# A change to a kernel

A Trainium2 kernel in raw Bass. Each change is traced through the code before it is run; then its result is given, and at the end why.

## The inputs

From the reference program:

~~~python
D_MODEL = 1024
BATCH = 1
SEQ = 512
DEPTH = 2
DA_HEADS = 8
DA_HEAD_DIM = 64
DA_WIDTH = DA_HEADS * 2 * DA_HEAD_DIM
SSD_WIDTH = D_MODEL
SSD_HEAD_DIM = 64
SSD_HEADS = SSD_WIDTH // SSD_HEAD_DIM
SSD_GROUPS = 2
SSD_STATE = 128
SSD_CONV = 4
SSD_CHUNK = 128
SSD_CONV_DIM = SSD_WIDTH + 2 * SSD_GROUPS * SSD_STATE
SW_HEADS = 16
SW_KV_HEADS = 2
SW_GQ = SW_HEADS // SW_KV_HEADS
SW_HEAD_DIM = 64
SW_WIDTH = SW_HEADS * SW_HEAD_DIM
SW_KV_WIDTH = SW_KV_HEADS * SW_HEAD_DIM
WINDOW = 128
Q_BLOCK = 128
EPS = 1e-5
N_EVEN = (DEPTH + 1) // 2
N_ODD = DEPTH // 2
EVEN_IN = 4 * DA_WIDTH + SSD_WIDTH + SSD_CONV_DIM + SSD_HEADS
EVEN_SPLITS = [DA_WIDTH, 2 * DA_WIDTH, 3 * DA_WIDTH, 4 * DA_WIDTH,
               4 * DA_WIDTH + SSD_WIDTH, 4 * DA_WIDTH + SSD_WIDTH + SSD_CONV_DIM]
ODD_IN = 2 * SW_WIDTH + 2 * SW_KV_WIDTH
ODD_SPLITS = [SW_WIDTH, SW_WIDTH + SW_KV_WIDTH, SW_WIDTH + 2 * SW_KV_WIDTH]
DEPTH_2 = 1
HEAD_DIM = 64
SB_HEADS = 4
DSA_HEADS = 4
NSA_HEADS = 4
def setup_inputs(seed=0):
    out = dict(first_inputs(seed))
    for name, value in second_inputs(seed + 1).items():
        if name != "x":
            out[name + "_2"] = value
    return out
def setup_inputs(seed=0):
    import zlib
    import numpy as np
    out = dict(_drawn_inputs(seed))
    spreads = {}
    factors = {'conv_b_a': 2.788,
     'ssd_norm_a': 3.955,
     'lambda_q1_a': 8.0,
     'lambda_k1_a': 8.0,
     'lambda_k2_a': 2.8,
     'subln_a': 6.812,
     'norm_c': 7.126,
     'b_in_c': 4.336,
     'cmp_pos_k_2': 8.0,
     'cmp_pos_v_2': 3.475,
     'norm_mem_q_2': 8.0,
     'norm_mem_kv_2': 6.816,
     'sinks_c': 4.913,
     'norm_ffn_2': 8.0}
    for name, (base, spread) in spreads.items():
        noise = np.random.default_rng([zlib.crc32(name.encode()), seed]).standard_normal(out[name].shape)
        drawn = base * np.exp(spread * noise) if base else spread * noise
        out[name] = __import__('jax').numpy.asarray(drawn.astype(out[name].dtype))
    for name, factor in factors.items():
        out[name] = (out[name] * factor).astype(out[name].dtype)
    return out
~~~

## The kernel

This version passes the check below. Parts that the changes do not touch are left out, as marked.

~~~python
import math
from contextlib import ExitStack
import concourse.bass as bass
import numpy as np
from concourse import mybir
F32 = mybir.dt.float32
F32R = mybir.dt.float32r
ALU = mybir.AluOpType
ACT = mybir.ActivationFunctionType
AXX = mybir.AxisListType.X
P = 128
D = 1024
S = 512
NT = S // P
KD = D // P
# ... lines 16 to 27 left out
LAMBDA_INIT = 0.8 - 0.6 * math.exp(-0.3 * 0)
# ... lines 29 to 32 left out
for _n, _w in [("ident", P), ("tri_le", P), ("tri_gt", P), ("neg_ge", P), ("neg_ones", P), ("strict_neg", P),
               ("strict01", P), ("ones", P), ("alibi", S), ("sw", 2 * P), ("causal", S), ("cos", S), ("sin", S),
               ("cmp_neg", NT * 32), ("cmp01", NT * 32), ("sw_q", 8)]:
# ... lines 36 to 40 left out
for _n, _w in [("norm_a", 8), ("norm_c", 8), ("norm_mix", 8), ("norm_mem_q", 8), ("norm_mem_kv", 8),
               ("norm_ffn", 8), ("ssd_norm", 8), ("subln", 1), ("conv_w", 48), ("conv_b", 12), ("bq", 8), ("bk", 1), ("bv", 1),
               ("pos", 32), ("bg", 8), ("w2", 192)]:
    COLS[_n] = (_at, _w)
    _at += _w
N_COLS = _at
ROWS = {}
_at = 0
for _n, _w in [("dt_bias", 16), ("a_log", 16), ("d_skip", 16), ("sinks", 16), ("lq1", 64), ("lk1", 64),
               ("lq2", 64), ("lk2", 64)]:
    ROWS[_n] = (_at, _w)
# ... lines 52 to 58 stand in the diff
for _n, _c in STAGES:
    START[_n] = _at
    _at += _c
N_UNITS = _at
def build(nc, w_dram, x_dram, mem_dram, const_dram, cols_dram, rows_dram, big_dram, out_dram):
    ctx = ExitStack()
    with ctx:
# ... lines 66 to 78 left out
        LINE = 512
# ... lines 80 to 82 left out
        H_PLACE, HL_PLACE = take(KD * S, LINE), take(KD * S, LINE)
        h_hi = at("h_hi", [P, KD, S], F32R, H_PLACE)
        h_lo = at("h_lo", [P, KD, S], F32R, HL_PLACE)
        ARENA = take(26624, LINE)
        arena = at("arena", [P, 26624], F32, ARENA)
        raw = sb("raw", [P, RAW, UNIT], LINE)
        x = sb("x", [P, NT, D], LINE)
        scr = sb("scr", [P, 4096], LINE)
# ... lines 91 to 96 left out
        ps = ctx.enter_context(nc.psum_tensor("ps", [P, 8, 512], F32))
# ... lines 98 to 111 left out
        def col(name, i=0, n=1):
            a = COLS[name][0] + i
            return cols[:, a:a + n]
# ... lines 115 to 117 left out
        def part(a, shape):
# ... lines 119 to 121 left out
            v = arena[:, a:a + n]
# ... lines 123 to 125 left out
        ident = const("ident")
# ... lines 127 to 156 left out
        def cut_low(eng, u):
            eng.wait_ge(hi_ready, u + 1)
            eng.tensor_tensor(cut_lo[:, u % CUT, :], raw[:, u % RAW, :], cut_hi[:, u % CUT, :].bitcast(F32),
                              ALU.subtract).then_inc(lo_ready, 1)
# ... lines 161 to 163 left out
        def product(pe, out, left, right, start, stop):
            a = pe.matmul(out, left[0], right[0], start=start, stop=False)
            pe.matmul(out, left[0], right[1], start=False, stop=False)
            return a, pe.matmul(out, left[1], right[0], start=False, stop=stop)
# ... lines 168 to 241 left out
        class Lambda(Part):
            def act(self, act):
                act.wait_ge(lam_dots, 2)
                act.activation(small[:, 334:336], small[:, 332:334], ACT.Exp).then_inc(lam_exps, 1)
                act.activation(small[:, 336:352], row("a_log"), ACT.Exp).then_inc(lam_exps, 1)
                act.wait_ge(tables_loaded, 16)
            def dve(self, dve):
                dve.wait_ge(small_loaded, 32)
                dve.tensor_tensor(scr[:, 0:64], row("lq1"), row("lk1"), ALU.mult).then_inc(setup_chain, 1)
                dve.tensor_tensor(scr[:, 64:128], row("lq2"), row("lk2"), ALU.mult).then_inc(setup_chain, 1)
                dve.wait_ge(setup_chain, 3)
                dve.tensor_reduce(small[:, 332:333], scr[:, 0:64], AXX, ALU.add).then_inc(lam_dots, 1)
                dve.tensor_reduce(small[:, 333:334], scr[:, 64:128], AXX, ALU.add).then_inc(lam_dots, 1)
                dve.tensor_scalar(subln8, col("subln"), 0.5 * (1.0 - LAMBDA_INIT), None, ALU.mult).then_inc(sub_ready, 1)
# ... lines 256 to 266 left out
        class Norm(Part):
# ... lines 268 to 276 left out
            def act(self, act):
# ... lines 278 to 289 left out
                for k in range(KD):
                    act.wait_ge(self.turned, k + 1)
                    act.activation(h_hi[:, k, 0:self.n_tok], ps[:, k, 0:self.n_tok], ACT.Copy,
                                   scale=col(self.gain, k)).then_inc(self.out_hi, 1)
            def add_eps(self, dve, t):
                dve.wait_ge(self.squared, t + 1)
                dve.tensor_scalar(ms[:, t:t + 1], ss[:, t:t + 1], self.eps, None, ALU.add).then_inc(self.mean, 1)
# ... lines 297 to 337 left out
        class Projection(Part):
            def __init__(self, tag, stage, jobs, outs, nt=NT, banks=(0, 1, 2, 3, 4, 5, 6, 7), norm=None, low="dve", beside=None):
                self.done, self.out_act, self.out_dve = sem(tag + "_done"), sem(tag + "_out_act"), sem(tag + "_out_dve")
# ... lines 341 to 363 left out
            def emptied(self, pe, i):
                n_banks = len(self.banks)
                j = max((j for j in range(i) if self.banks[j % n_banks] == self.banks[i % n_banks]), default=-1)
                if j >= 0:
                    who = self.outs[j][0]
                    n = sum(o[0] == who for o in self.outs[:j + 1])
                    pe.wait_ge(self.out_act if who == "act" else self.out_dve, n)
# ... lines 371 to 408 left out
            def act(self, act):
                for f in range(self.n + 1):
                    if f < self.n and not self.out_first:
                        cut_high(act, self.u0 + f + 1)
                    for i, (who, what, dst, arg) in enumerate(self.outs):
# ... lines 414 to 417 left out
                        if what == "copy":
                            act.activation(dst, bank, ACT.Copy, scale=arg).then_inc(self.out_act, 1)
                        elif what == "silu":
                            act.activation(dst, bank, ACT.Silu).then_inc(self.out_act, 1)
                        elif what == "tanh":
                            act.activation(dst, bank, ACT.Tanh, scale=arg).then_inc(self.out_act, 1)
# ... lines 424 to 509 left out
        class Turn(Part):
# ... lines 511 to 520 left out
            def silus(self, act):
                self.silus_issued = True
                for k in range(self.nk):
                    act.activation(self.gate(k), self.gate(k), ACT.Silu).then_inc(self.silued, 1)
            def act(self, act):
                if self.gate and not self.silus_issued:
                    self.silus(act)
                for k in range(self.nk):
                    if self.gate:
                        act.wait_ge(self.gated, k + 1)
                        act.activation(self.dst(k)[0], self.gate(k), ACT.Copy).then_inc(self.out_hi, 1)
# ... lines 532 to 547 left out
            def pool(self, pool):
                for k in range(self.nk if self.gate else 0):
                    pool.wait_ge(self.out_hi, k + 1)
                    pool.tensor_tensor(self.dst(k)[1], self.gate(k), self.dst(k)[0].bitcast(F32),
                                       ALU.subtract).then_inc(self.out_lo, 1)
            def wait_bank(self, pe, b):
                if b < self.nk:
                    pe.wait_ge(self.gated if self.gate else self.out_lo, b + 1)
# ... lines 556 to 568 left out
        def attend(tag, units, maps=1, fill=None, squares=None, lead=None):
# ... lines 570 to 580 left out
            def pe_turns(step):
# ... lines 582 to 592 left out
            def prob(i, m):
# ... lines 594 to 602 left out
            class Attention(Part):
# ... lines 604 to 681 left out
                def dve(self, dve):
                    links = [0]
# ... lines 684 to 689 left out
                    def link(ins):
                        links[0] += 1
                        ins.then_inc(dve_chain, 1)
                        dve.wait_ge(dve_chain, links[0])
# ... lines 694 to 703 left out
                                    link(dve.tensor_tensor(stat(RDEN, i), stat(RDEN, i), u["gate"], ALU.mult))
# ... lines 705 to 743 left out
        def attend_pairs(tag, units, width, fill=None, lead=None, rest=None):
# ... lines 745 to 755 left out
            def pe_turns(step, half):
# ... lines 757 to 763 left out
            def prob(i, m):
# ... lines 765 to 774 left out
            class Pairs(Part):
# ... lines 776 to 869 left out
                def dve(self, dve):
                    links = [0]
# ... lines 872 to 877 left out
                    def link(ins):
                        links[0] += 1
                        ins.then_inc(dve_chain, 1)
                        dve.wait_ge(dve_chain, links[0])
# ... lines 882 to 890 left out
                                link(dve.tensor_tensor(stat(RDEN, i), stat(RDEN, i), u["gate"], ALU.mult))
# ... lines 892 to 940 left out
        for tok, what in ((v_tok, "copy"), (z_tok, "silu")):
# ... lines 942 to 952 left out
        fill_g = Projection("in_a3", "in_a3", [("F",)] * 8, [("dve", "gate", gT[:, j, :], 1.0) for j in range(8)],
                            banks=(2, 3), low="pool")
# ... lines 955 to 973 left out
        class GateFill(Part):
            cuts = fill_g.n
            def pe_turns(self, pe, k):
# ... lines 977 to 993 left out
        gates = GateFill()
# ... lines 995 to 1004 left out
        class DtAndScale(Part):
# ... lines 1006 to 1011 left out
            def act(self, act):
# ... lines 1013 to 1015 left out
                act.activation(nabs, nabs, ACT.Exp).then_inc(dt_exp, 1)
# ... lines 1017 to 1024 left out
            def dve(self, dve):
                v, nabs, relu = small[:, 720:784], small[:, 784:848], small[:, 848:912]
                dve.wait_ge(dt_turned, 1)
                dve.tensor_tensor(v.rearrange("p (t h) -> p t h", t=NT),
                                  ps[:, 0, 0:64].rearrange("p (t h) -> p t h", t=NT),
                                  row("dt_bias").unsqueeze(1).broadcast_to([P, NT, 16]), ALU.add).then_inc(dt_chain, 1)
# ... lines 1031 to 1039 left out
                dve.tensor_tensor(dta.rearrange("p (t h) -> p t h", t=NT), dtv.rearrange("p (t h) -> p t h", t=NT),
                                  neg_a.unsqueeze(1).broadcast_to([P, NT, 16]), ALU.mult).then_inc(dta_ready, 1)
# ... lines 1042 to 1075 left out
        class TokenMajor(Part):
# ... lines 1077 to 1106 left out
            def act(self, act):
# ... lines 1108 to 1112 left out
                act.activation(decays, ps[:, 5, 0:192], ACT.Exp).then_inc(decays_ready, 1)
# ... lines 1114 to 1165 left out
        class Chunks(Part):
# ... lines 1167 to 1216 left out
            def act(self, act):
                for i in range(8):
# ... lines 1219 to 1229 left out
                    act.activation(exps[i % 2], exps[i % 2], ACT.Exp, scale=-1.0).then_inc(segs_exp, 1)
# ... lines 1231 to 1253 left out
            def dve(self, dve):
                links = [0]
                def link(ins):
                    links[0] += 1
                    ins.then_inc(ssd_chain, 1)
                    dve.wait_ge(ssd_chain, links[0])
# ... lines 1260 to 1306 left out
        class OutA(Part):
# ... lines 1308 to 1320 left out
            def turn(self, pe, y, k, bank, turned):
# ... lines 1322 to 1386 left out
            def act(self, act):
# ... lines 1388 to 1404 left out
                for k in range(8):
# ... lines 1406 to 1408 left out
                    act.activation(yb_hi[:, k, :], ps[:, self.right[k % 4], :], ACT.Copy,
                                   scale=col("ssd_norm", k)).then_inc(self.yb_hi_out, 1)
                for v in range(5, self.n):
                    cut_high(act, self.u0 + v)
            def gate(self, dve, k):
# ... lines 1414 to 1454 left out
            def pool(self, pool):
                for k in range(8):
# ... lines 1457 to 1460 left out
                    pool.tensor_tensor(h_lo[:, k, :], gate_a[:, k, :], h_hi[:, k, :].bitcast(F32),
                                       ALU.subtract).then_inc(self.ya_lo_out, 1)
# ... lines 1463 to 1477 left out
        HALVES = (slice(0, 64), slice(64, 128))
        c_hi, c_lo, keys_c, values_turned = (sem(m) for m in ("c_hi", "c_lo", "keys_c", "values_turned"))
        queries_c = sem("queries_c")
        class Stacks:
# ... lines 1482 to 1484 left out
            def later_act(self, act, f):
# ... lines 1486 to 1492 left out
                if i == 0:
                    act.wait_ge(c_lo, 2)
                    act.wait_ge(c_hi, 2)
                    for m, r in enumerate(HALVES):
                        act.dma_start(k_his[HALVES[1 - m], m, :].bitcast(F32), k_his[r, m, :].bitcast(F32)).then_inc(keys_c, 16)
                        for to in HALVES:
                            act.dma_start(k_los[to, m, :].bitcast(F32), k_once_lo[r, :].bitcast(F32)).then_inc(keys_c, 16)
                elif 2 <= i < 10:
# ... lines 1501 to 1504 left out
                    for m, r in enumerate(HALVES):
                        act.dma_start(stack[HALVES[1 - m], m, :].bitcast(F32), lo[r, :].bitcast(F32)).then_inc(queries_c, 16)
# ... lines 1507 to 1527 left out
        fill_c = Projection("in_c2", "in_c2", [("F",)] * 8,
                            [("dve", "bias", gT[:, j, :], (col("bg", j), 1.0)) for j in range(8)],
                            banks=(6, 7), low="pool")
# ... lines 1531 to 1545 left out
        fill_c.span = len(units) + 2
# ... lines 1547 to 1550 left out
        turn_c = Turn("oc", lambda t, k: o_tok[:, t, k * P:(k + 1) * P], lambda k: (h_hi[:, k, :], h_lo[:, k, :]), 8,
                      gate=lambda k: gT[:, k, :])
# ... lines 1553 to 1665 left out
        ft = part(0, [15, S])
        tv = part(7680, [NT, 512])
        gm = part(9728, [24, S])
# ... lines 1669 to 1679 left out
        class Mixer(Part):
# ... lines 1681 to 1689 left out
            def copy_keys(self, act, j):
                act.wait_ge(rope_done, j + 1)
                for i in range(2):
                    for r in HALVES:
                        act.dma_start(ft[r, TILES[j] + i, :], key_pairs[HALVES[i], j - 6, :]).then_inc(keys_m, 16)
# ... lines 1695 to 1757 left out
            def turn(self, dve, j):
# ... lines 1759 to 1768 left out
            def dve(self, dve):
# ... lines 1770 to 1790 left out
                for t in range(NT):
                    dve.wait_ge(self.done, N_FT + t + 1)
                    dve.tensor_copy(tv[:, t, :], self.bank(N_FT + t)).then_inc(self.plain_dve, 1)
# ... lines 1794 to 1818 left out
        class StickBreaking(Part):
# ... lines 1820 to 1869 left out
            def act(self, act):
# ... lines 1871 to 1877 left out
                def exponential(h):
                    for b in range(NT):
                        act.wait_ge(sb_nabs, 4 * h + b + 1)
                        act.activation(nab[:, b, b * P:S], nab[:, b, b * P:S], ACT.Exp, scale=-1.0).then_inc(sb_exp, 1)
# ... lines 1882 to 1885 left out
                def weights(h):
                    for b in range(NT):
# ... lines 1888 to 1890 left out
                        act.activation(sb_p[:, b, b * P:S], z_bank(h, b), ACT.Exp).then_inc(sb_w, 1)
# ... lines 1892 to 1908 left out
            def dve(self, dve):
                filler = fill_m2.dve(dve)
                def softplus(h):
# ... lines 1912 to 1920 left out
                    for b in range(NT):
                        dve.wait_ge(sb_hi, 4 * h + b + 1)
                        dve.tensor_tensor(spl(spl_lo, h, b, b), nab[:, b, b * P:S], spl(spl_hi, h, b, b).bitcast(F32),
                                          ALU.subtract).then_inc(sb_sp, 1)
                for mask, name in ((ident_r, "ident"), (strict_r, "strict_neg"), (ge_r, "neg_ge"), (ones_r, "neg_ones")):
                    dve.tensor_copy(mask, const(name)).then_inc(sb_masks, 1)
                for t in range(NT):
                    dve.tensor_scalar(tv[:, t, 448:452], tv[:, t, 448:452], 1.0 / 16, None, ALU.mult)\
# ... lines 1929 to 1939 left out
                        softplus(h + 1)
                for _ in filler:
                    pass
        sel = arena[:, 25088:26624]
        sel_at = (None, 0, 256, 640)
# ... lines 1945 to 1956 stand in the diff
            return scr[:, relu_at[t][h]:relu_at[t][h] + (t + 1) * P]
        blocks = part(1024, [32, 32])
        block_hi = at("block_hi", [P, 32, 64], F32R, ARENA + 17920)
        block_lo = at("block_lo", [P, 32, 64], F32R, ARENA + 19968)
        hid_k = small[:, 848:880]
        hid_v4 = small[:, 400:528]
        kc_T = small[:, 528:560]
        vc_diag = small[:, 560:816]
        gelued = at("gelued", [64, P], F32, ARENA + 1024)[:, :]
        cm_zero, cm_diag, cm_blocks, cm_hi, cm_lo, cm_hid, cm_gelu, cm_turned, cm_hidden, cm_two, cm_out = (
            sem(m) for m in ("cm_zero", "cm_diag", "cm_blocks", "cm_hi", "cm_lo", "cm_hid", "cm_gelu", "cm_turned",
                             "cm_hidden", "cm_two", "cm_out"))
        def make_blocks(pool):
            pool.wait_ge(ix_scored, 12)
            pool.memset(blocks, 0.0).then_inc(cm_zero, 1)
            for half in (block_hi, block_lo):
                pool.memset(half[:, :, :].bitcast(F32), 0.0).then_inc(cm_zero, 1)
            pool.wait_ge(cm_zero, 3)
            src = ft[:, 10, :].rearrange("p (n j) -> p j n", j=16)
            for half in range(2):
                pool.tensor_tensor(blocks[:, half * 16:half * 16 + 16, 0:N_CMP], src[:, :, half:half + N_CMP],
                                   col("pos", half * 16, 16).unsqueeze(2).broadcast_to([P, 16, N_CMP]),
# ... lines 1979 to 1981 left out
        class Selection:
            span = 17
            costs = [w + 187 if r < P // 8 else w // 4 for w in (256, 384, 512) for r in range(P // 8 + 1)]
            def rounds(self, step):
                share = sum(self.costs) * min(step, self.span) // self.span
# ... lines 1987 to 1994 left out
            def pe(self, pe, filler):
                for t in range(1, NT):
                    w = (t + 1) * P
                    for h in range(4):
                        i = 4 * (t - 1) + h
                        hp = (h % 2) * 64
                        if i >= 6:
                            pe.wait_ge(ix_relu, i - 5)
                        elif i == 5:
                            pe.wait_ge(sb_out, 16)
                        pe.matmul(ps[:, i % 6, 0:w], ft[hp:hp + 64, 2 + h // 2, t * P:(t + 1) * P],
                                  ft[hp:hp + 64, 7, 0:w], start=True, stop=True).then_inc(ix_scored, 1)
                for _ in range(KD):
# ... lines 2008 to 2010 left out
            def act(self, act, filler):
# ... lines 2012 to 2021 left out
                for t in range(NT):
                    act.activation(tv[:, t, 452:464], tv[:, t, 452:464], ACT.Tanh, scale=0.5).then_inc(gates_done, 1)
                for j in range(10):
                    act.activation(gm[:, j, :], gm[:, j, :], ACT.Tanh, scale=0.5).then_inc(gate_m2, 1)
            def dve(self, dve, filler):
                sums = tops = 0
                next(filler)
                for t in range(1, NT):
                    w = (t + 1) * P
                    acc = const("causal")[:, S - w:S]
                    for h in range(4):
# ... lines 2033 to 2035 left out
                        dve.scalar_tensor_tensor(selected(t), relu_of(t, h), tv[:, t, 448 + h:449 + h], acc,
# ... lines 2037 to 2040 left out
                dve.tensor_scalar(tv[:, :, 452:464], tv[:, :, 452:464], 1.0, 0.5, ALU.add, ALU.mult)\
# ... lines 2042 to 2059 left out
        for j, (kt, vo) in enumerate(((8, 320), (9, 384))):
            for t in range(NT):
                w = (t + 1) * P
                for h in (0, 2):
                    units.append(dict(q=[token(ft[r, 4 + h // 2, :], t) for r in HALVES],
                                      k=[ft[r, kt, 0:w] for r in HALVES], w=w,
                                      mask=const("causal")[:, S - w:S], slope=[1.0, 1.0],
                                      v=[[tv[:, b, vo:vo + 64]] * 2 for b in range(t + 1)],
                                      out=o_abc[:, t, 512 + h * 64:512 + (h + 2) * 64],
                                      gate=tv[:, t, 453 + j + 3 * h:457 + j + 3 * h:3], add=j == 1))
# ... lines 2070 to 2090 stand in the diff
                        if q * 8 + l == 31:
# ... lines 2092 to 2111 stand in the diff
                yield
                for f in self.steps:
                    what = self.plan[f]
                    if what.startswith("gates a"):
                        next(gates_a)
                    elif what == "gates b":
                        next(gates_b)
                    elif what == "blocks high":
                        act.wait_ge(cm_blocks, 2)
                        for j, r in enumerate(HALVES):
# ... lines 2122 to 2129 stand in the diff
                        cut_high(act, self.u_cmp + int(what[-1]))
                    yield
# ... lines 2132 to 2137 stand in the diff
                    what = self.plan[f]
                    if what == "blocks low":
                        for j, r in enumerate(HALVES):
                            dve.wait_ge(cm_hi, j + 1)
                            dve.tensor_tensor(block_lo[r, :, 32 * j:32 * j + 32], blocks[r, :, :],
                                              block_hi[r, :, 32 * j:32 * j + 32].bitcast(F32), ALU.subtract)\
# ... lines 2144 to 2159 stand in the diff
                    elif what.startswith("scale"):
                        norm_kv.scale(dve, int(what[-1]))
                    yield
        for t in range(NT):
            w = (t + 1) * P
            for h in (0, 2):
                units.append(dict(q=[token(ft[r, h // 2, :], t) for r in HALVES], k=[ft[r, 6, 0:w] for r in HALVES],
                                  w=w, mask=selected(t) if t else const("causal")[:, S - w:S], slope=[1.0, 1.0],
                                  v=[[tv[:, b, 256:320]] * 2 for b in range(t + 1)],
                                  out=o_abc[:, t, 256 + h * 64:256 + (h + 2) * 64]))
                if t:
                    units[-1]["mask_ready"] = (ix_sel, t)
        other_attentions = attend_pairs("swa", units, S, fill=GatesAndBlocks(), lead=Selection())
        cs_names = ["cs_scored", "cs_chain", "cs_shifted", "cs_exp", "cs_prob", "cs_turned", "cs_pT", "cs_valued",
# ... lines 2174 to 2180 stand in the diff
        def per_row(a):
            return a.unsqueeze(2).broadcast_to([P, 16, 32])
        def per_tile(name):
            return const(name).rearrange("p (t n) -> p t n", t=NT).unsqueeze(2).broadcast_to([P, NT, 4, 32])
        class MemoryNorm(Norm):
            def square(self, act, t):
                act.wait_ge(mem_loaded, 16)
                act.wait_ge(cm_turned, 1)
# ... lines 2189 to 2193 left out
                for t in range(2):
                    pool.wait_ge(self.mean, t + 1)
                    pool.tensor_tensor(rs[:, t:t + 1], ms[:, t:t + 1], neg_half[:, 0:1], ALU.pow).then_inc(self.rooted, 1)
            def pe(self, pe):
                pe.wait_ge(self.scaled, 2)
                for k in range(KD):
# ... lines 2200 to 2206 stand in the diff
            def act(self, act):
                for k in range(KD):
                    act.wait_ge(self.turned, k + 1)
                    act.activation(h_hi[:, k, 0:self.n_tok], ps[:, k, 0:self.n_tok], ACT.Copy,
                                   scale=col(self.gain, k)).then_inc(self.out_hi, 1)
            def dve(self, dve):
                for k in range(KD):
                    dve.wait_ge(self.out_hi, k + 1)
                    dve.scalar_tensor_tensor(h_lo[:, k, 0:self.n_tok], ps[:, k, 0:self.n_tok], col(self.gain, k),
                                             h_hi[:, k, 0:self.n_tok].bitcast(F32), ALU.mult, ALU.subtract)\
# ... lines 2217 to 2219 left out
        fill_kv = Projection(
            "mem_kv", "mem_kv", [("F",)] * 2 + [("T", 256, 4)],
            [("act", "copy", mem_kT[:, 0, :], 1.0), ("dve", "copy", mem_kT[:, 1, :], 1.0),
             ("act", "copy", mem_v[:, 0, :], 1.0), ("dve", "copy", mem_v[:, 1, :], 1.0)], nt=2, banks=(0, 1, 5, 6),
            norm=norm_kv, low="pool")
        class CompressedKeys(Part):
            cuts = fill_kv.n
            def pool(self, pool):
                fill_kv.pool(pool)
            def pe(self, pe):
                filler = fill_kv.pe(pe)
# ... lines 2231 to 2244 stand in the diff
                for t in range(NT):
                    last = pe.transpose(ps[:, 4, t * P:(t + 1) * P], cs_flat[:, t * P:(t + 1) * P], ident)
                last.then_inc(cs_turned, 1)
                fill_unit()
                pe.wait_ge(cs_pT, 1)
                for t in range(NT):
                    last = pe.matmul(ps[:, 2 + t // 2, t % 2 * 256:(t % 2 + 1) * 256],
                                     cs_turned_p[:, t * P:(t + 1) * P], vc_diag, start=True, stop=True)
                    if t % 2:
                        last.then_inc(cs_valued, 1)
                for _ in filler:
# ... lines 2256 to 2263 stand in the diff
                act.activation(cs_turned_p, ps[:, 4, :], ACT.Copy).then_inc(cs_pT, 1)
# ... lines 2265 to 2291 stand in the diff
                next(filler)
                for i in range(2):
                    dve.wait_ge(cs_valued, i + 1)
                    dve.tensor_tensor(o_abc[:, 2 * i:2 * i + 2, 512:768], ps[:, 2 + i, :].rearrange("p (t d) -> p t d", t=2),
                                      o_abc[:, 2 * i:2 * i + 2, 512:768], ALU.add).then_inc(cs_out, 1)
                for _ in filler:
                    pass
        last_read[START["in_m3a"] + 1] = fill_m2.done, fill_m2.n
        last_read[START["mem_kv"] + 1] = fill_m3b.done, fill_m3b.n
# ... lines 2301 to 2307 left out
        m_sum = scr[:, 0:4096].rearrange("p (j s) -> p j s", j=8)
        m_new = part(6144, [4, S])
        class Up(Part):
            cuts, nk = 6, 8
            u0 = START["up"]
# ... lines 2313 to 2315 left out
            def pe(self, pe):
                pe.wait_ge(turn_o.out_lo, 6)
                for i in range(24):
# ... lines 2319 to 2323 left out
                    for k in range(2):
                        at_w = (2 * j + k) * P
                        a, z = product(pe, ps[:, i % 8, :], [v[:, at_w:at_w + P] for v in w],
# ... lines 2327 to 2341 left out
            def dve(self, dve):
                for i in range(24):
# ... lines 2344 to 2352 left out
                    dve.scalar_tensor_tensor(m_new[:, j, :] if br else m_sum[:, tile, :], gm[:, 8 * br + tile, :],
                                             1.0, ps[:, i % 8, :], ALU.add, ALU.mult).then_inc(up_gated, 1)
                    if i >= 20:
# ... lines 2356 to 2358 left out
                        self.low(dve, i - 20)
                for j in range(4, 8):
                    self.low(dve, j)
            def low(self, dve, j):
                dve.wait_ge(merged_hi, j + 1)
                dve.scalar_tensor_tensor(h_lo[:, j, :], m_sum[:, j, :], 0.5, h_hi[:, j, :].bitcast(F32), ALU.mult,
                                         ALU.subtract).then_inc(merged_lo, 1)
# ... lines 2366 to 2378 left out
        up = Up()
# ... lines 2380 to 2387 left out
        fill_q.span, fill_q.starts = 3, (0, KD - 1)
# ... lines 2389 to 2407 left out
        class FeedForward(Part):
# ... lines 2409 to 2436 left out
            def dve(self, dve):
                for j in range(NFF + 1):
# ... lines 2439 to 2447 left out
                    if j:
                        dve.wait_ge(self.hi, j)
                        dve.tensor_tensor(ff[1][:, j - 1, :], prod_of[:, (j - 1) % 3, :],
                                          ff[0][:, j - 1, :].bitcast(F32), ALU.subtract).then_inc(self.lo, 1)
# ... lines 2452 to 2460 left out
def tables():
# ... lines 2462 to 2466 left out
    put("ident", i == j)
# ... lines 2468 to 2486 left out
    for t in range(NT):
        ok = (n < N_CMP) & (n * 16 + 31 <= t * P + i)
        a = CONSTS["cmp_neg"][0] + t * 32
        c[:, a:a + 32] = np.where(ok, 0.0, NEG)
        a = CONSTS["cmp01"][0] + t * 32
        c[:, a:a + 32] = ok
    return c
def kernel(**inputs):
# ... lines 2495 to 2498 left out
    def feature(w):
        for j in range(w.shape[1] // P):
            stream.append(w[:, j * P:(j + 1) * P].reshape(KD, P, P).transpose(1, 0, 2).reshape(P, UNIT))
# ... lines 2502 to 2512 left out
    feature(w[:, 0:2048])
    chunk(w[:, 2048:3072], 512, 2)
    chunk(w[:, 4096:5120], 512, 2)
    feature(np.concatenate([w[:, 6656:6672], np.zeros((D, P - 16), np.float32)], 1))
    feature(w[:, 5120:6656])
    feature(w[:, 3072:4096])
    chunk(a["w_out_a"][0], 512, 2)
    w = a["w_in_c"][0]
    feature(w[:, 1024:1280])
    feature(w[:, 0:1024])
    feature(w[:, 1280:2304])
    rows_of(a["w_out_c"][0])
    w = a["w_in_2"][0]
    names = ["q_a", 256, "k_a", 256, "v_a", 256, "q_b", 256, "k_b", 64, "v_b", 64, "q_idx", 256, "k_idx", 64,
             "w_idx", 4, "q_c", 256, "k_cmp", 64, "v_cmp", 64, "k_sel", 64, "v_sel", 64, "k_win", 64, "v_win", 64,
             "g_c", 12, "g_merge", 3072]
    p, at = {}, 0
    for name, n in zip(names[::2], names[1::2]):
        p[name] = w[:, at:at + n]
        at += n
    feature(np.concatenate([p["q_b"], p["q_idx"], p["q_c"], p["k_b"], p["k_idx"], p["k_sel"], p["k_win"],
# ... lines 2534 to 2544 stand in the diff
    for half in range(2):
        for br in range(3):
            v = a["w_up_2"][0, br][:, half * 512:(half + 1) * 512].reshape(2, P, 4, P)
            stream.append(v.transpose(1, 2, 0, 3).reshape(P, UNIT))
    rows_of(a["w_out_2"][0])
    feature(a["w_mem_q_2"][0])
    rows_of(a["w_mem_o_2"][0])
    w = a["w_ffn_in_2"][0]
    for j in range(NFF):
        feature(w[:, j * P:(j + 1) * P])
        feature(w[:, FF + j * P:FF + (j + 1) * P])
# ... lines 2556 to 2583 left out
~~~

## The check

Each version is built for the chip and then run in the instruction-level simulator with its race detector on. The run must end, and the outputs must be finite and agree with the reference within bounds. A version can fail by a data race, a semaphore race, a deadlock, NaN or inf, wrong values, a read of memory that it has not written, or a refusal by the build. The simulator fills memory that was never written with NaN and refuses most reads of bytes that still belong to an earlier tile. The race detector takes semaphore waits and drains, with what follows from them, as order. Queue order serves between TensorE's matmuls and transposes, except in the row-tile case below; on another engine it does not order a compute instruction's write after an earlier compute instruction's read, whatever the distance. It also counts as data races, when nothing orders them, two engines on one PSUM bank and 32-partition quadrant, reads included; two matmuls from different row tiles of one tiling mode into one bank and quadrant; and two Pool instructions in which different Q7 cores both read or both write the same 16 partitions, the cores being counted from each operand's start partition. A wait on an engine's compute instruction covers its earlier compute instructions. Most reads of SBUF or PSUM bytes last written under another tensor's name are refused, padding included.

## Change 1, to the kernel above

~~~diff
--- before.py
+++ after.py
@@ -52,7 +52,7 @@
     _at += _w
 N_ROWS = _at
 STAGES = [("in_a", 33), ("in_a2", 12), ("in_a3", 8), ("out_a", 16), ("in_c", 10), ("in_c2", 8), ("out_c", 8), ("in_m", 17),
-          ("in_m2", 10), ("in_m3a", 3), ("cmp", 4), ("in_m3b", 11), ("mem_kv", 4), ("up", 6),
+          ("in_m2", 10), ("in_m3a", 6), ("cmp", 4), ("in_m3b", 8), ("mem_kv", 4), ("up", 6),
           ("out_m", 8), ("mem_q", 1), ("mem_q2", 1), ("mem_out", 2), ("ffn_in", 2 * NFF), ("ffn_out", NFF)]
 START = {}
 _at = 0
@@ -1945,12 +1945,10 @@
         relu_at = ((), (0, 256, 512, 768), (1024, 1408, 1792, 2176), (2560, 3072, 3584, 0))
         ix_scored, ix_relu, ix_sum, ix_top, ix_sel, gate_m2 = (
             sem(m) for m in ("ix_scored", "ix_relu", "ix_sum", "ix_top", "ix_sel", "gate_m2"))
-        fill_m3a = Projection("in_m3a", "in_m3a", [("F",)] * 3,
-                              [("act", "tanh", gm[:, 10 + j, :], 0.5) for j in range(3)], banks=(6, 7), low="pool")
-        fill_m3b = Projection("in_m3b", "in_m3b", [("F",)] * 11,
-                              [("act", "tanh", gm[:, 13 + j, :], 0.5) for j in range(11)],
-                              banks=(6, 6, 7, 6, 7, 6, 7, 6, 7, 6, 7), low="pool")
-        fill_m3b.out_first = True
+        fill_m3a = Projection("in_m3a", "in_m3a", [("F",)] * 6,
+                              [("act", "tanh", gm[:, 10 + j, :], 0.5) for j in range(6)], banks=(6, 7), low="pool")
+        fill_m3b = Projection("in_m3b", "in_m3b", [("F",)] * 8,
+                              [("act", "tanh", gm[:, 16 + j, :], 0.5) for j in range(8)], banks=(7, 6), low="pool")
         def selected(t):
             return sel[:, sel_at[t]:sel_at[t] + (t + 1) * P]
         def relu_of(t, h):
@@ -2070,21 +2068,22 @@
         class GatesAndBlocks(Part):
             n = cuts = fill_m3a.n + 4 + fill_m3b.n
             u0, u_cmp = fill_m3a.u0, START["cmp"]
-            pe_turns, span = KD * (fill_m3a.n + fill_m3b.n + 1), 26
-            plan = {8: "gates a", 16: "gates a", 18: "blocks high", 20: "blocks low", 24: "gates a, cut 1", 28: "cut 2",
-                    32: "cut 3", 36: "cut 4", 42: "gelu", 46: "hidden", 52: "out",
-                    84: "square 0", 92: "square 1", 100: "eps", 108: "scale 0", 116: "scale 1"}
+            pe_turns, span = KD * (fill_m3a.n + fill_m3b.n + 1), 27
+            plan = {8: "gates a", 16: "gates a", 24: "gates a", 32: "gates a", 40: "gates a", 42: "blocks high",
+                    44: "blocks low", 48: "gates a, cut 1", 52: "cut 2", 56: "cut 3", 60: "cut 4", 66: "gelu",
+                    70: "hidden", 76: "out", 82: "square 0", 84: "shift 0", 90: "square 1", 94: "shift 1", 97: "exp",
+                    100: "eps", 102: "prob", 108: "scale 0", 116: "scale 1"}
             plan.update({KD * (fill_m3a.n + 2 + f): "gates b" for f in range(1, fill_m3b.n)})
             steps = sorted(plan)
             starts = tuple(f - KD for f in steps)
             def pe(self, pe):
                 yield from fill_m3a.pe(pe)
-                pe.wait_ge(fill_m3a.out_act, 2)
+                pe.wait_ge(fill_m3a.out_act, 5)
                 pe.wait_ge(cm_lo, 2)
                 for q in range(4):
                     w = unit(pe, self.u_cmp + q)
                     for l in range(8):
-                        a, z = product(pe, ps[0:64, 7, 0:P], (block_hi[:, q * 8 + l, :], block_lo[:, q * 8 + l, :]),
+                        a, z = product(pe, ps[0:64, 6, 0:P], (block_hi[:, q * 8 + l, :], block_lo[:, q * 8 + l, :]),
                                        [v[:, l * P:(l + 1) * P] for v in w], q + l == 0, q * 8 + l == 31)
                         if l == 0:
                             a.then_inc(weights_used, 1)
@@ -2092,20 +2091,31 @@
                             z.then_inc(cm_hid, 1)
                         if l % 2:
                             yield
-                pe.wait_ge(fill_m3a.out_act, 3)
+                pe.wait_ge(fill_m3a.out_act, 6)
                 gate_turns = fill_m3b.pe(pe)
                 for turn in range(KD * fill_m3b.n):
                     if turn == 6:
                         pe.wait_ge(cm_gelu, 1)
-                        pe.transpose(ps[:, 7, 256:320], gelued, ident[0:64, 0:64]).then_inc(cm_turned, 1)
+                        pe.transpose(ps[:, 5, 384:448], gelued, ident[0:64, 0:64]).then_inc(cm_turned, 1)
                     if turn == 12:
                         pe.wait_ge(cm_hidden, 2)
-                        pe.matmul(ps[:, 7, 0:32], col("w2", 0, P), hid_k, start=True, stop=True)
-                        pe.matmul(ps[:, 7, 32:96], hid_v4, col("w2", P, 64), start=True, stop=True).then_inc(cm_two, 1)
-                    if turn == 2 * KD:
+                        pe.matmul(ps[:, 5, 128:160], col("w2", 0, P), hid_k, start=True, stop=True)
+                        pe.matmul(ps[:, 5, 160:224], hid_v4, col("w2", P, 64), start=True, stop=True).then_inc(cm_two, 1)
+                    if turn == 18:
                         pe.wait_ge(cm_out, 5)
+                        self.scores(pe, 0)
+                    if turn == 28:
+                        pe.wait_ge(cs_chain, 1)
+                        self.scores(pe, 1)
                     next(gate_turns)
                     yield
+            def scores(self, pe, odd):
+                r = HALVES[odd]
+                for i in range(8):
+                    t, h = i // 2, 2 * (i % 2) + odd
+                    last = pe.matmul(ps[:, 5, P + i * 32:P + i * 32 + 32], ft[r, 4 + h // 2, t * P:(t + 1) * P],
+                                     kc_T[r, :], start=True, stop=True)
+                last.then_inc(cs_scored, 1)
             def act(self, act):
                 gates_a, gates_b = fill_m3a.act(act), fill_m3b.act(act)
                 next(gates_a)
@@ -2122,8 +2132,11 @@
                             act.activation(block_hi[r, :, 32 * j:32 * j + 32], blocks[r, :, :], ACT.Copy).then_inc(cm_hi, 1)
                     elif what == "gelu":
                         act.wait_ge(cm_hid, 1)
-                        act.activation(gelued, ps[0:64, 7, 0:P], ACT.Gelu_apprx_tanh).then_inc(cm_gelu, 1)
+                        act.activation(gelued, ps[0:64, 6, 0:P], ACT.Gelu_apprx_tanh).then_inc(cm_gelu, 1)
                         next(gates_b)
+                    elif what == "exp":
+                        act.wait_ge(cs_shifted, 1)
+                        act.activation(cs_flat, cs_flat, ACT.Exp).then_inc(cs_exp, 1)
                     elif what.startswith("square"):
                         norm_kv.square(act, int(what[-1]))
                     if "cut" in what:
@@ -2132,6 +2145,11 @@
                 for _ in gates_b:
                     pass
             def dve(self, dve):
+                links = [0]
+                def link(ins):
+                    links[0] += 1
+                    ins.then_inc(cs_chain, 1)
+                    dve.wait_ge(cs_chain, links[0])
                 dve.memset(vc_diag, 0.0).then_inc(cm_diag, 1)
                 yield
                 for f in self.steps:
@@ -2144,16 +2162,35 @@
                                .then_inc(cm_lo, 1)
                     elif what == "hidden":
                         dve.wait_ge(cm_turned, 1)
-                        dve.tensor_copy(hid_k, ps[:, 7, 256:288]).then_inc(cm_hidden, 1)
+                        dve.tensor_copy(hid_k, ps[:, 5, 384:416]).then_inc(cm_hidden, 1)
                         dve.tensor_copy(hid_v4.rearrange("p (h n) -> p h n", h=4),
-                                        ps[:, 7, 288:320].unsqueeze(1).broadcast_to([P, 4, 32])).then_inc(cm_hidden, 1)
+                                        ps[:, 5, 416:448].unsqueeze(1).broadcast_to([P, 4, 32])).then_inc(cm_hidden, 1)
                     elif what == "out":
                         dve.wait_ge(cm_two, 1)
-                        dve.tensor_copy(kc_T, ps[:, 7, 0:32]).then_inc(cm_out, 1)
+                        dve.tensor_copy(kc_T, ps[:, 5, 128:160]).then_inc(cm_out, 1)
                         dve.wait_ge(cm_diag, 1)
                         for h in range(4):
                             rows_h = slice(32 * h, 32 * h + 32)
-                            dve.tensor_copy(vc_diag[rows_h, h * 64:(h + 1) * 64], ps[rows_h, 7, 32:96]).then_inc(cm_out, 1)
+                            dve.tensor_copy(vc_diag[rows_h, h * 64:(h + 1) * 64], ps[rows_h, 5, 160:224]).then_inc(cm_out, 1)
+                    elif what.startswith("shift"):
+                        odd = int(what[-1])
+                        dve.wait_ge(cs_scored, odd + 1)
+                        link(dve.tensor_tensor(cs_p4[:, :, odd::2, :],
+                                               ps[:, 5, P:P + 256].rearrange("p (t h n) -> p t h n", t=NT, h=2),
+                                               per_tile("cmp_neg")[:, :, 0:2, :], ALU.add))
+                        if odd:
+                            link(dve.tensor_reduce(cs_max, cs_p, AXX, ALU.max))
+                            dve.tensor_tensor(cs_p, cs_p, per_row(cs_max), ALU.subtract).then_inc(cs_shifted, 1)
+                    elif what == "prob":
+                        dve.wait_ge(cs_exp, 1)
+                        link(dve.tensor_tensor(cs_p4, cs_p4, per_tile("cmp01"), ALU.mult))
+                        link(dve.tensor_reduce(cs_den, cs_p, AXX, ALU.add))
+                        link(dve.tensor_scalar(cs_den, cs_den, 1e-30, None, ALU.max))
+                        link(dve.reciprocal(cs_den, cs_den))
+                        gate = tv[:, :, 452:464].rearrange("p t (h g) -> p t h g", g=3)[:, :, :, 0]
+                        den4 = cs_den.rearrange("p (t h) -> p t h", t=NT)
+                        link(dve.tensor_tensor(den4, den4, gate, ALU.mult))
+                        dve.tensor_tensor(cs_p, cs_p, per_row(cs_den), ALU.mult).then_inc(cs_prob, 1)
                     elif what == "eps":
                         for t in range(2):
                             norm_kv.add_eps(dve, t)
@@ -2174,7 +2211,7 @@
                     "cs_out"]
         cs_scored, cs_chain, cs_shifted, cs_exp, cs_prob, cs_turned, cs_pT, cs_valued, cs_out = (
             sem(m) for m in cs_names)
-        cs_flat, cs_turned_p = scr[:, 0:512], scr[:, 512:1024]
+        cs_flat, cs_turned_p = arena[:, 3584:4096], arena[:, 5120:5632]
         cs_p = cs_flat.rearrange("p (i n) -> p i n", n=32)
         cs_p4 = cs_flat.rearrange("p (t h n) -> p t h n", t=NT, h=4)
         cs_max, cs_den = small[:, 816:832], small[:, 832:848]
@@ -2200,7 +2237,7 @@
                     if k == 5:
                         pe.wait_ge(*other_attentions.outputs)
                     if k == 6:
-                        pe.wait_ge(cs_shifted, 1)
+                        pe.wait_ge(fill_m3b.out_act, fill_m3b.n)
                     for t in range(2):
                         last = pe.transpose(ps[:, k, t * P:(t + 1) * P], self.xs[:, t, k * P:(k + 1) * P], ident)
                     last.then_inc(self.turned, 1)
@@ -2231,14 +2268,6 @@
                 def fill_unit():
                     for _ in range(KD):
                         next(filler)
-                pe.wait_ge(fill_m3b.out_act, fill_m3b.n)
-                for i in range(16):
-                    t, h = i // 4, i % 4
-                    hp = (h % 2) * 64
-                    at_s = (2 * t + h // 2) * 32
-                    last = pe.matmul(ps[:, 6 + h % 2, at_s:at_s + 32], ft[hp:hp + 64, 4 + h // 2, t * P:(t + 1) * P],
-                                     kc_T[hp:hp + 64, :], start=True, stop=True)
-                last.then_inc(cs_scored, 1)
                 norm_kv.pe(pe)
                 fill_unit()
                 pe.wait_ge(cs_prob, 1)
@@ -2256,8 +2285,6 @@
                     pass
             def act(self, act):
                 filler = fill_kv.act(act)
-                act.wait_ge(cs_shifted, 1)
-                act.activation(cs_flat, cs_flat, ACT.Exp).then_inc(cs_exp, 1)
                 next(filler)
                 norm_kv.act(act)
                 act.wait_ge(cs_turned, 1)
@@ -2265,27 +2292,6 @@
                 for _ in filler:
                     pass
             def dve(self, dve):
-                links = [0]
-                def link(ins):
-                    links[0] += 1
-                    ins.then_inc(cs_chain, 1)
-                    dve.wait_ge(cs_chain, links[0])
-                dve.wait_ge(cs_scored, 1)
-                for odd in range(2):
-                    link(dve.tensor_tensor(cs_p4[:, :, odd::2, :],
-                                           ps[:, 6 + odd, 0:256].rearrange("p (t h n) -> p t h n", t=NT, h=2),
-                                           per_tile("cmp_neg")[:, :, 0:2, :], ALU.add))
-                link(dve.tensor_reduce(cs_max, cs_p, AXX, ALU.max))
-                dve.tensor_tensor(cs_p, cs_p, per_row(cs_max), ALU.subtract).then_inc(cs_shifted, 1)
-                dve.wait_ge(cs_exp, 1)
-                link(dve.tensor_tensor(cs_p4, cs_p4, per_tile("cmp01"), ALU.mult))
-                link(dve.tensor_reduce(cs_den, cs_p, AXX, ALU.add))
-                link(dve.tensor_scalar(cs_den, cs_den, 1e-30, None, ALU.max))
-                link(dve.reciprocal(cs_den, cs_den))
-                gate = tv[:, :, 452:464].rearrange("p t (h g) -> p t h g", g=3)[:, :, :, 0]
-                den4 = cs_den.rearrange("p (t h) -> p t h", t=NT)
-                link(dve.tensor_tensor(den4, den4, gate, ALU.mult))
-                dve.tensor_tensor(cs_p, cs_p, per_row(cs_den), ALU.mult).then_inc(cs_prob, 1)
                 norm_kv.dve(dve)
                 filler = fill_kv.dve(dve)
                 next(filler)
@@ -2534,11 +2540,11 @@
                             p["k_cmp"], p["v_cmp"], p["q_a"], p["k_a"]], 1))
     chunk(np.concatenate([p["v_a"], p["v_b"], p["v_sel"], p["v_win"], p["w_idx"], p["g_c"],
                           np.zeros((D, 48), np.float32)], 1), 512, 2)
-    feature(p["g_merge"][:, 0:13 * P])
+    feature(p["g_merge"][:, 0:16 * P])
     w1 = [a[n][0].reshape(4, 8, 64, P).transpose(0, 2, 1, 3).reshape(4, 64, UNIT) for n in ("cmp_w1_k_2", "cmp_w1_v_2")]
     for q in range(4):
         stream.append(np.concatenate([w1[0][q], w1[1][q]], 0))
-    feature(p["g_merge"][:, 13 * P:])
+    feature(p["g_merge"][:, 16 * P:])
     kv = a["w_mem_kv_2"][0]
     feature(kv[:, 0:256])
     chunk(kv[:, 256:512], 256, 4)
~~~

### Trace

1. The hunks, in order.
 - STAGES: in_m3a 3→6 units, in_m3b 11→8.
 - Projections: fill_m3a has 6 jobs on banks (6,7) into gm 10..15. fill_m3b has 8 jobs on banks (7,6) into gm 16..23. `out_first` is dropped.
 - GatesAndBlocks: span 27 and a new plan. The compression product goes to bank 6, the small transpose and matmuls to bank 5. `scores` and the softmax move in here (cs_scored, cs_chain, cs_shifted, cs_exp, cs_prob).
 - cs_flat and cs_turned_p move from scr to arena 3584:4096 and 5120:5632.
 - MemoryNorm.pe: the wait at k == 6 becomes fill_m3b.out_act.
 - CompressedKeys loses its scores, exp and softmax.
 - Host: g_merge is split at 16·P.

2. Does the weight stream still match? 6+4+8 = 18 and 3+4+11 = 18, so later STARTs are unchanged. The host emits 16 g_merge features for in_m2's 10 plus in_m3a's 6, then 4 cmp units, then 8. gm rows 10+5 = 15 and 16+7 = 23 stay within 24. `cuts` is 18 both times. This closes.

3. Are all high cuts made exactly once? In fill_m3a.act, `cut_high(act, self.u0 + f + 1)` runs for f = 0..5 and cuts u0+1..u0+6; u0+6 is u_cmp. The initial next gives f=0, and steps 8,16,24,32,40,48 give f=1..6. At 48, f=6 cuts nothing and outputs job 5, then "cut 1" cuts u_cmp+1. Steps 52, 56 and 60 cut +2, +3 and +4, the last being fill_m3b's first unit. "gelu" gives fill_m3b f=0, and keys 8·(8+f) = 72,80,...,120 give f=1..7. The drain gives f=8. None of these keys equals another plan key (66,70,76,82,84,90,94,97,100,102,108,116). This closes.

4. Can dropping `out_first` deadlock? The old banks began 6,6, so job 1 needed job 0's output before it could start. With (7,6), `emptied` makes job i wait for output i-2, issued in iteration i-1. The cut in iteration i therefore stands behind the output that job i needs. fill_m3a already has this two-bank shape. No cycle appears.

5. Banks 6 and 7. Jobs 0,2,4 of fill_m3a use bank 6 and jobs 1,3,5 use bank 7. The product into bank 6 waits `out_act, 5`, which is job 4's tanh. fill_m3b job 0 on bank 7 waits out_act 6. Job 1 on bank 6 starts at turn 8, after `pe.wait_ge(cm_gelu, 1)` at turn 6, so the gelu has finished reading bank 6. The accumulation in bank 6 runs from q+l == 0 to 31 without another fill start there. Closed.

6. Do the turn counts agree with the plan? Six units give 48 turns, cmp gives 4·4 = 16, and fill_m3b starts at 64. The transpose is at 70 ("hidden" 70), the second pair at 76 ("out" 76), scores 0 at 82 ("shift 0" 84), and scores 1 at 92 ("shift 1" 94). Exp is at 97 and prob at 102. Dependencies run forward: cm_hid → gelu → cm_turned → hidden → cm_two → out (1+4 = 5 increments) → cs_scored 1 → cs_chain 1 → cs_scored 2 → shifted → exp → prob. `cs_chain` is raised by VectorE alone, and `links` lives across yields. Each start is f-8. The step scheduler is left out; nothing printed closes a cycle.

7. Row tiles in bank 5. `r = HALVES[odd]` keeps all eight matmuls of one call in one 64-row tile. The second call waits cs_chain 1, VectorE's read of the first result, which itself waited cs_scored 1. The two row tiles are ordered, and columns 128:384 are read before reuse. The transpose with K=64 uses tile 0, as scores 0 does. Heads are right: h = 2·(i%2)+odd, and `cs_p4[:, :, odd::2, :]` receives (t, 2, 32) in that order. Each of these matmuls is a complete group, so clearing bits between them harms none of them.

8. Is bank 5 shared with the attention? `if k == 5: pe.wait_ge(*other_attentions.outputs)` says its outputs are read from bank 5. The new columns start at 128, so bytes would be disjoint from a 128-column output. The Trainium skill's PSUM page says collisions go by bank and quadrant, reads included, and that a start clears the bank's bits on the written quadrants. Two questions follow: can TensorE write here while VectorE reads an output, and can a fill turn split an output's accumulation group?

9. A schedule that is safe exists. "hidden" starts at 62 for turn 70, so VectorE can block on cm_turned before it reads the output of the unit whose value matmuls were last issued. That output read then follows the transpose, and the next value matmuls wait for it, hence also for the earlier copies. At 120/27 ≈ 4.4 turns a step, 8 turns are 1.8 steps. Whether placement inside a step gives this, and whether fill turns stay outside value groups, is decided in the left-out attend_pairs lines. No printed line shows a conflict.

10. The arena moves. cs_flat is ft row 7, read by TensorE in Selection. VectorE writes it after cs_scored 1, a later TensorE instruction, and matmuls complete in program order. cs_turned_p is ft row 10, read by GpSimd in make_blocks; ScalarE waited cm_blocks 2 before and writes it much later. Scores read ft rows 4 and 5, which are neither. Both views are slices of `arena` itself, as ft is through `part`, so the name matches. small 816:848 lies between vc_diag (ends 816) and hid_k (848).

11. Is the removed wait on fill_m3b.out_act before the norm transposes missed? Banks 0..4 belong to the attention, and TensorE's last value matmuls already needed the last probabilities and their turned copy. Bank 5 waits for the outputs, which follow shift 1 in VectorE's order. Banks 6 and 7 get the wait at k == 6. h_hi is rewritten after `turned`, behind fill_m3b's matmuls on the same TensorE queue. Closed. ScalarE exp waits cs_shifted, prob waits cs_exp, and the cs_flat transposes wait cs_prob.

12. Weighing. Streams, cuts, banks 6/7, row tiles, chains and arena reuse close on printed lines. The riskiest new access is the writing of bank 5 beside the attention's outputs. The early starts can place VectorE's waits so that it is ordered, and the split by `odd` with the wait on cs_chain 1 closes the row-tile part. The forecast is a pass, with a bank-5 data race as the main alternative.

Verdict before the run: it passes the check (chance of passing: 66 in 100).

### Result

The version failed with a data race.

~~~text
PsumBankConflict: PSUM bank conflict (core 0): DVE READ(ps) and the earlier PE WRITE(ps) both use PSUM bank 5, partitions 0-31, and nothing orders them: the earlier instruction is PE instruction #4449 and engine DVE is only synchronized with PE instructions through #4444.
Prior Instruction I-9029 :  PE Matmult wait:S[cm_gelu]>=1 out=[dt.float32@ps_set+2944:[[4096, 128], [1, 64]]] in=[dt.float32@consts_59_set:[[3592, 64], [1, 64]], dt.float32@gelued_8017_set:[[128, 64], [1, 128]]] start_tensor_calc=True stop_tensor_calc=True is_transpose=True tile_size=(64, 128) tile_position=(0, 0)  update:S[cm_turned]++1
Current Instruction I-10712 : DVE TensorScalarPtr wait:S[swa_valued]>=22 out=[dt.float32@arena_54_set+23296:[[26624, 128], [1, 64]]] in=[dt.float32@ps_set+2560:[[4096, 128], [1, 64]], dt.float32@small_62_set+320:[[936, 128], [1, 1]], dt.float32@arena_54_set+23296:[[26624, 128], [1, 64]]] op0=AluOpType.mult reverse0=False op1=AluOpType.add reverse1=False apply_transpose=False is_tensor_scalar_addr=False is_scalar_tensor_tensor=True is_tensor_tensor_scan=False negate_second_output=False 
~~~

## Trying a fix

The message pairs two accesses to bank 5, which starts at 5·512 = 2560. PE #4449 is the `gelued` transpose to `ps[:, 5, 384:448]`, at 2560 + 384 = 2944. The later DVE instruction reads 64 attention-output columns at 2560; its `swa_valued` wait reaches only PE #4444. The transpose follows the value matmuls but waits only `cm_gelu`, and the disjoint columns do not help. Step 9 trusted a placement that does not occur. The change moved these writes to bank 5; the two w2 matmuls and `scores` repeat the slip. The repair needs a bank that the attention never uses. Bank 6 is free after the gelu if `fill_m3b` keeps jobs 0 to 3 on bank 7. That needs `out_first`, and job 4 must wait for shift 1's read.

~~~diff
--- before.py
+++ after.py
@@ -1949,5 +1949,7 @@
                               [("act", "tanh", gm[:, 10 + j, :], 0.5) for j in range(6)], banks=(6, 7), low="pool")
         fill_m3b = Projection("in_m3b", "in_m3b", [("F",)] * 8,
-                              [("act", "tanh", gm[:, 16 + j, :], 0.5) for j in range(8)], banks=(7, 6), low="pool")
+                              [("act", "tanh", gm[:, 16 + j, :], 0.5) for j in range(8)],
+                              banks=(7, 7, 7, 7, 6, 7, 6, 7), low="pool")
+        fill_m3b.out_first = True
         def selected(t):
             return sel[:, sel_at[t]:sel_at[t] + (t + 1) * P]
@@ -2097,9 +2099,9 @@
                     if turn == 6:
                         pe.wait_ge(cm_gelu, 1)
-                        pe.transpose(ps[:, 5, 384:448], gelued, ident[0:64, 0:64]).then_inc(cm_turned, 1)
+                        pe.transpose(ps[:, 6, 384:448], gelued, ident[0:64, 0:64]).then_inc(cm_turned, 1)
                     if turn == 12:
                         pe.wait_ge(cm_hidden, 2)
-                        pe.matmul(ps[:, 5, 128:160], col("w2", 0, P), hid_k, start=True, stop=True)
-                        pe.matmul(ps[:, 5, 160:224], hid_v4, col("w2", P, 64), start=True, stop=True).then_inc(cm_two, 1)
+                        pe.matmul(ps[:, 6, 128:160], col("w2", 0, P), hid_k, start=True, stop=True)
+                        pe.matmul(ps[:, 6, 160:224], hid_v4, col("w2", P, 64), start=True, stop=True).then_inc(cm_two, 1)
                     if turn == 18:
                         pe.wait_ge(cm_out, 5)
@@ -2108,4 +2110,6 @@
                         pe.wait_ge(cs_chain, 1)
                         self.scores(pe, 1)
+                    if turn == 4 * KD:
+                        pe.wait_ge(cs_chain, 2)
                     next(gate_turns)
                     yield
@@ -2114,5 +2118,5 @@
                 for i in range(8):
                     t, h = i // 2, 2 * (i % 2) + odd
-                    last = pe.matmul(ps[:, 5, P + i * 32:P + i * 32 + 32], ft[r, 4 + h // 2, t * P:(t + 1) * P],
+                    last = pe.matmul(ps[:, 6, P + i * 32:P + i * 32 + 32], ft[r, 4 + h // 2, t * P:(t + 1) * P],
                                      kc_T[r, :], start=True, stop=True)
                 last.then_inc(cs_scored, 1)
@@ -2163,19 +2167,19 @@
                     elif what == "hidden":
                         dve.wait_ge(cm_turned, 1)
-                        dve.tensor_copy(hid_k, ps[:, 5, 384:416]).then_inc(cm_hidden, 1)
+                        dve.tensor_copy(hid_k, ps[:, 6, 384:416]).then_inc(cm_hidden, 1)
                         dve.tensor_copy(hid_v4.rearrange("p (h n) -> p h n", h=4),
-                                        ps[:, 5, 416:448].unsqueeze(1).broadcast_to([P, 4, 32])).then_inc(cm_hidden, 1)
+                                        ps[:, 6, 416:448].unsqueeze(1).broadcast_to([P, 4, 32])).then_inc(cm_hidden, 1)
                     elif what == "out":
                         dve.wait_ge(cm_two, 1)
-                        dve.tensor_copy(kc_T, ps[:, 5, 128:160]).then_inc(cm_out, 1)
+                        dve.tensor_copy(kc_T, ps[:, 6, 128:160]).then_inc(cm_out, 1)
                         dve.wait_ge(cm_diag, 1)
                         for h in range(4):
                             rows_h = slice(32 * h, 32 * h + 32)
-                            dve.tensor_copy(vc_diag[rows_h, h * 64:(h + 1) * 64], ps[rows_h, 5, 160:224]).then_inc(cm_out, 1)
+                            dve.tensor_copy(vc_diag[rows_h, h * 64:(h + 1) * 64], ps[rows_h, 6, 160:224]).then_inc(cm_out, 1)
                     elif what.startswith("shift"):
                         odd = int(what[-1])
                         dve.wait_ge(cs_scored, odd + 1)
                         link(dve.tensor_tensor(cs_p4[:, :, odd::2, :],
-                                               ps[:, 5, P:P + 256].rearrange("p (t h n) -> p t h n", t=NT, h=2),
+                                               ps[:, 6, P:P + 256].rearrange("p (t h n) -> p t h n", t=NT, h=2),
                                                per_tile("cmp_neg")[:, :, 0:2, :], ALU.add))
                         if odd:
~~~

Bank 5 goes back to the attention alone. In bank 6 the transpose waits for the gelu, each later group waits for VectorE's read of the previous one, and job 4 waits `cs_chain` 2, the last score read. Jobs 1 to 3 now each wait for the tanh just before them; `out_first` puts it ahead of the next cut, as in the passing kernel. The main risks are a deadlock from placement in the left-out step lines and a hidden second fault. Chance of passing: 77 in 100.

The patched version passed the check.

The run confirms the bank-6 layout in the simulator; the patched version was not run on a chip. The patch cures the fault and keeps the moved softmax. It gives up the two-bank alternation of `fill_m3b` jobs 0 to 3. "The repair needs a bank that the attention never uses" is too strong: a wait for VectorE's output read would also order the pair. That "the two w2 matmuls and `scores` repeat the slip" is not shown: the message names only the transpose. They wait for later VectorE copies, and their place among the attention's reads rests on left-out lines. The attention's list of banks is left out too; that bank 6 is free of it rests on the run. "That needs `out_first`" rests on the left-out `cut_high` and was not tested alone.

## Why change 1 failed

The message and the Trainium skill's PSUM page both decide by bank and 32-partition quadrant, so disjoint columns do not help. A wait on ScalarE's gelu does not cover VectorE's reads of the attention outputs.

In the kernel before the change these small results lay in bank 7, a fill bank, and the scores in banks 6 and 7 after `fill_m3b.out_act`.

A chip is exposed too: when the accesses overlap in time, the page measures `PSUM_COLLISION`, status 1004 and mostly wrong data for the reader. Whether this pair overlaps on a chip is not run.

The trace in hindsight. Step 9 is the error. Step 8 had asked the right question, drawn from `if k == 5: pe.wait_ge(*other_attentions.outputs)`. Step 9 answered with "VectorE can block on cm_turned before it reads the output", a possible placement, not an order. It then closed on "No printed line shows a conflict".

The printed test was the waits before the transpose. The one printed directly before it is `pe.wait_ge(cm_gelu, 1)`; gelu waits `cm_hid`, raised by TensorE. Neither names an output read. The attention's own waits on TensorE and ScalarE are left out; the message settles that none of them orders this pair.

Step 12 carried the error into the verdict: it called bank 5 the riskiest access and rested it on early starts that "can place VectorE's waits so that it is ordered". The `cs_chain` wait it also names closes the row-tile part, as it says, but it stands after the transpose and does not order it. Step 11's "Banks 0..4 belong to the attention" had no printed line behind it.

Step 8's second worry, a start clearing bits inside an attention group in bank 5, was never settled. It is not run as a failure, and the patched version no longer has it from these writes, since they left bank 5.

The counts of cuts and gate rows in steps 2 and 3, and of TensorE's turns in step 6, hold.

To carry over. When a change moves side matmuls into a PSUM bank that a concurrent attention loop uses for its outputs, pair each moved TensorE write with the reads of that bank and quadrant by VectorE or ScalarE. Require waits that order each pair, either the write after the read or the read after the write. Disjoint columns, or a step schedule that could happen to order them, do not count.
